# A change to a kernel

A Trainium2 kernel in Tile. Each change is traced through the code before it is run; then its result is given, and at the end why.

## The inputs

From the reference program:

~~~python
D_MODEL = 1024
BATCH = 1
SEQ = 256
DEPTH = 2
HEAD_DIM = 64
A_HEADS = 8
A_KV_HEADS = 2
B_GROUPS = ((128, 1), (512, 4), (2048, 16))
B_HEADS_PER_GROUP = 4
B_HEADS = len(B_GROUPS) * B_HEADS_PER_GROUP
GRID_W = 64
ROPE_THETA = 10000.0
Q_BLOCK = 128
N_EXPERTS = 16
N_GROUPS = 4
EXPERTS_PER_GROUP = N_EXPERTS // N_GROUPS
TOP_K = 2
D_EXPERT = 256
LN_EPS = 1e-5
RMS_EPS = 1e-6
DN_ALPHA = (2.0 * DEPTH) ** 0.25
DN_BETA = (8.0 * DEPTH) ** -0.25
A_Q = A_HEADS * HEAD_DIM
A_KV = A_KV_HEADS * HEAD_DIM
B_W = B_HEADS * HEAD_DIM
B_OUT = B_HEADS_PER_GROUP * HEAD_DIM
N_IN = A_Q + 2 * A_KV + 3 * B_W + 2 * D_MODEL
IN_SPLITS = (A_Q, A_Q + A_KV, A_Q + 2 * A_KV, A_Q + 2 * A_KV + B_W,
             A_Q + 2 * A_KV + 2 * B_W, A_Q + 2 * A_KV + 3 * B_W)
N_MEM = 256
N_BRANCH = 4
BRANCH_WIDTH = D_MODEL // N_BRANCH
IN_WIDTH = 9 * BRANCH_WIDTH
RET_HEADS = BRANCH_WIDTH // HEAD_DIM
RET_CHUNK = 128
POOL_WINDOWS = (2, 4, 8, 16)
POOL_GROUPS = len(POOL_WINDOWS)
def setup_inputs(seed=0):
    out = dict(first_inputs(seed))
    for name, value in second_inputs(seed + 1).items():
        if name != "x":
            out[name + "_2"] = value
    return out
def setup_inputs(seed=0):
    import zlib
    import numpy as np
    out = dict(_drawn_inputs(seed))
    spreads = {}
    factors = {'b_ada': 2.77,
     'q_norm_g': 8.0,
     'k_norm_g': 8.0,
     'norm_mem_g_2': 8.0,
     'ret_norm_g_2': 6.711,
     'pool_scale_2': 4.303,
     'na_q_norm_g_2': 8.0,
     'na_k_norm_g_2': 8.0,
     'na_rpb_2': 64.0,
     'mem_q_norm_g_2': 8.0,
     'mem_k_norm_g_2': 8.0,
     'norm_ffn_g_2': 2.978}
    for name, (base, spread) in spreads.items():
        noise = np.random.default_rng([zlib.crc32(name.encode()), seed]).standard_normal(out[name].shape)
        drawn = base * np.exp(spread * noise) if base else spread * noise
        out[name] = __import__('jax').numpy.asarray(drawn.astype(out[name].dtype))
    for name, factor in factors.items():
        out[name] = (out[name] * factor).astype(out[name].dtype)
    return out
~~~

## The kernel

This version passes the check below. Parts that the changes do not touch are left out, as marked.

~~~python
import math
from contextlib import ExitStack
import numpy as np
import concourse.bass as bass
import concourse.tile as tile
from concourse import mybir
F = mybir.dt.float32
R = mybir.dt.float32r
I32 = mybir.dt.int32
AF = mybir.ActivationFunctionType
OP = mybir.AluOpType
AX = mybir.AxisListType
DEPTH = 2
D = 1024
S = 256
NE = 16
FF = 2816
ALPHA = (2.0 * DEPTH) ** 0.25
LN_EPS = 1e-5
RMS_EPS = 1e-6
SLOPES = [2.0 ** (-8.0 * (h + 1) / 12) for h in range(12)]
NB8, NRAW, NHI, NLO, NT2 = 10, 4, 3, 3, 6
CV_C = 0
CV_BADA = 8
CV_MIX = CV_BADA + 96
CV_MEM = CV_MIX + 16
CV_FFN = CV_MEM + 16
CV_PSC = CV_FFN + 16
CV_RET = CV_PSC + 4
CV_NAQ = CV_RET + 4
CV_NAK = CV_NAQ + 2
CV_MQ = CV_NAK + 2
CV_MK = CV_MQ + 2
CV_N = CV_MK + 2
class Net:
    def __init__(self, tc, a, out, ctx, dbg=None):
        self.tc, self.nc, self.a, self.out = tc, tc.nc, a, out
        self.dbg_hook = dbg
        P = lambda name, bufs, **k: ctx.enter_context(tc.tile_pool(name=name, bufs=bufs, **k))
        self.const = P("const", 1)
        self.big = P("big", NB8)
        self.wr = P("wr", NRAW)
        self.wh = P("wh", NHI)
        self.wl = P("wl", NLO)
        self.sm = P("sm", 1)
        self.ps = P("ps", 1, space=bass.MemoryType.PSUM)
    def b8(self, shape, dt=F, name="b8"):
        return self.big.tile(shape, dt, name=name, tag="b8")
    def t2(self, shape, dt=F, name="t2"):
        return self.sm.tile(shape, dt, name=name, tag="t2", bufs=NT2)
    def small(self, shape, name, bufs=2, dt=F):
        return self.sm.tile(shape, dt, name=name, tag=name, bufs=bufs)
    def acc(self, name="acc"):
        return self.ps.tile([128, 512], F, name=name, tag="acc", bufs=4)
    def tp(self, name="tp"):
        return self.ps.tile([128, 512], F, name=name, tag="tp", bufs=2)
    def sb(self, name="sb"):
        return self.ps.tile([128, 512], F, name=name, tag="sb", bufs=2)
    def dbg(self, name, ap):
        if self.dbg_hook:
            self.dbg_hook(self, name, ap)
    def raw(self, pieces, shape):
        r = self.wr.tile(shape, F, name="wraw", tag="wraw")
        for sl, ap in pieces:
            self.nc.sync.dma_start(sl(r), ap)
        return r
    def split(self, pieces, shape):
        r = self.raw(pieces, shape)
        h = self.wh.tile(shape, R, name="whi", tag="whi")
        l = self.wl.tile(shape, R, name="wlo", tag="wlo")
        self.nc.scalar.copy(h, r)
        self.nc.vector.tensor_sub(l, r, h.bitcast(F))
        return h, l
    @staticmethod
    def rows(w, k0, nk, c0, nc_):
        ld = w.shape[1]
        return bass.AP(tensor=w.tensor, offset=w.offset + k0 * 128 * ld + c0,
                       ap=[[ld, 128], [128 * ld, nk], [1, nc_]])
    def wblk(self, w, k0, nk, c0, ncol):
        return self.split([(lambda t: t, self.rows(w, k0, nk, c0, ncol))], [128, nk, ncol])
    def mm3(self, ps, l, r, first, last):
        mm = self.nc.tensor.matmul
        mm(ps, l[0], r[0], start=first, stop=False)
        mm(ps, l[0], r[1], start=False, stop=False)
        mm(ps, l[1], r[0], start=False, stop=last)
    def rstd(self, var, n, eps, scale=1.0):
        nc = self.nc
        v = self.small([128, 16], "rs_v", 3)
        r = self.small([128, 16], "rs_r", 4)
        nc.vector.tensor_scalar(v[:, :n], var, scale, eps, op0=OP.mult, op1=OP.add)
        nc.gpsimd.tensor_tensor(r[:, :n], v[:, :n], self.mhalf[:, :n], op=OP.pow)
        return r[:, :n]
    def ln_stats(self, x):
        nc = self.nc
        st = self.small([128, 2, 6], "ln_st", 3)
        mv = self.small([128, 2], "ln_mv", 4)
        for k in range(2):
            nc.vector.bn_stats(st[:, k], x[:, k * 512:(k + 1) * 512])
        nc.vector.bn_aggr(mv, st)
        return mv[:, 0:1], self.rstd(mv[:, 1:2], 1, LN_EPS)
    def head_rstd(self, x, nh):
        nc = self.nc
        sq = self.t2([128, 512], name="sq")
        ss = self.small([128, 16], "ssq", 3)
        nc.scalar.activation(sq[:, :nh * 64], x, AF.Square)
        nc.vector.tensor_reduce(ss[:, :nh], sq[:, :nh * 64].rearrange("p (h d) -> p h d", d=64),
                                axis=AX.X, op=OP.add)
        return self.rstd(ss[:, :nh], nh, RMS_EPS, 1.0 / 64)
    def to_fm(self, z, scale=None, shift=None):
        nc = self.nc
        hi = self.b8([128, 8, 256], R, name="fm_hi")
        lo = self.b8([128, 8, 256], R, name="fm_lo")
        for b in range(4):
            p = self.tp()
            for i in range(2):
                for t in range(2):
                    f = 2 * b + i
                    nc.tensor.transpose(p[:, i * 256 + t * 128:i * 256 + (t + 1) * 128],
                                        z[:, t, f * 128:(f + 1) * 128], self.ident)
            fs = slice(2 * b, 2 * b + 2)
            if shift is None:
                for i in range(2):
                    f = 2 * b + i
                    nc.scalar.activation(hi[:, f], p[:, i * 256:(i + 1) * 256], AF.Copy,
                                         scale=scale[:, f:f + 1])
                for i in range(2):
                    f = 2 * b + i
                    nc.vector.scalar_tensor_tensor(lo[:, f], p[:, i * 256:(i + 1) * 256],
                                                   scale[:, f:f + 1], hi[:, f].bitcast(F),
                                                   op0=OP.mult, op1=OP.subtract)
            else:
                v = self.t2([128, 2, 256], name="fmv")
                for i in range(2):
                    f = 2 * b + i
                    nc.scalar.activation(v[:, i], p[:, i * 256:(i + 1) * 256], AF.Identity,
                                         scale=scale[:, f:f + 1], bias=shift[:, f:f + 1])
                nc.vector.tensor_copy(hi[:, fs], v)
                nc.vector.tensor_sub(lo[:, fs], v, hi[:, fs].bitcast(F))
        return hi, lo
    def proj_tm(self, x, w, c0, ncol, tok=2):
        nk = w.shape[0] // 128
        kb = 2048 // ncol
        banks = [self.acc() for _ in range(tok)]
        for k0 in range(0, nk, kb):
            n = min(kb, nk - k0)
            h, l = self.wblk(w, k0, n, c0, ncol)
            self._tm(banks, x, (h, l), k0, n, ncol, k0 == 0, k0 + n == nk)
        return banks
    def _tm(self, banks, x, hl, k0, n, ncol, first, last):
        for t, ps in enumerate(banks):
            ts = slice(t * 128, (t + 1) * 128)
            for k in range(n):
                f = k0 + k
                self.mm3(ps[:, :ncol], (x[0][:, f, ts], x[1][:, f, ts]), (hl[0][:, k], hl[1][:, k]),
                         first and k == 0, last and k == n - 1)
    def fm_bank(self, x, hl, col0, nk, nfeat=2, kf=0):
        ps = self.acc()
        for i in range(nfeat):
            cs = slice(col0 + i * 128, col0 + (i + 1) * 128)
            for k in range(nk):
                self.mm3(ps[:, i * 256:(i + 1) * 256], (hl[0][:, k, cs], hl[1][:, k, cs]),
                         (x[0][:, kf + k], x[1][:, kf + k]), k == 0, k == nk - 1)
        return ps
    def softmax2(self, s, n=2, w=256, inplace=False):
# ... lines 165 to 175 left out
        return p
    def split_to(self, hi, lo, ps, scale=None):
        nc = self.nc
        if scale is None:
            nc.scalar.copy(hi, ps)
            nc.vector.tensor_sub(lo, ps, hi.bitcast(F))
        else:
            nc.scalar.activation(hi, ps, AF.Copy, scale=scale)
            nc.vector.scalar_tensor_tensor(lo, ps, scale, hi.bitcast(F), op0=OP.mult, op1=OP.subtract)
    def setup(self):
        nc, a = self.nc, self.a
        C = lambda shape, name, dt=F: self.const.tile(shape, dt, name=name)
        self.cv = C([128, CV_N], "cv")
        self.ident = C([128, 128], "ident")
        self.x = self.b8([128, 2, D], name="x")
        nc.sync.dma_start(self.cv, a["cv"])
        nc.sync.dma_start(self.x, a["x"].rearrange("b (t p) d -> p (b t) d", p=128))
        nc.sync.dma_start(self.ident, a["k_ident"])
        self.iota = C([128, 128], "iota")
        self.tril = C([128, 128], "tril")
        self.gsel = C([128, 4, 4, 2], "gsel")
        nc.gpsimd.dma_start(self.iota, a["k_iota"])
        nc.gpsimd.dma_start(self.tril, a["k_tril"])
        nc.gpsimd.dma_start(self.gsel, a["k_gsel"])
        self.ones = C([128, 128], "ones")
        nc.vector.memset(self.ones, 1.0)
        self.mhalf = C([128, 16], "mhalf")
        nc.vector.memset(self.mhalf, -0.5)
        self.cond = C([128, 8], "cond")
        nc.scalar.activation(self.cond, self.cv[:, CV_C:CV_C + 8], AF.Silu)
        self.wrt = C([128, 8, NE], "wrt")
        nc.gpsimd.dma_start(self.wrt, self.rows(a["w_router"], 0, 8, 0, NE))
        self.rbias = C([128, NE], "rbias")
        nc.gpsimd.dma_start(self.rbias, bass.AP(tensor=a["router_bias"].tensor, offset=0,
                                                ap=[[0, 128], [1, NE]]))
    def ada_piece(self, l, pc):
        nc = self.nc
        w = self.a["w_ada"][l]
        acc = self.b8([128, 2048], name="ada_acc")
        for k in range(8):
            r = self.raw([(lambda t: t, bass.AP(tensor=w.tensor, offset=w.offset + k * 128 * 6 * D + pc * 2048,
                                                ap=[[6 * D, 128], [1, 2048]]))], [128, 2048])
            if k == 0:
                nc.vector.tensor_scalar_mul(acc, r, self.cond[:, 0:1])
            else:
                nc.vector.scalar_tensor_tensor(acc, r, self.cond[:, k:k + 1], acc, op0=OP.mult, op1=OP.add)
        return acc
    def ada_cols(self, l, acc, off, j, plus, name):
        nc = self.nc
        ps = self.tp()
        for f in range(8):
            nc.tensor.matmul(ps[:, f:f + 1], acc[:, off + f * 128:off + (f + 1) * 128],
                             self.ones[:, 0:1], start=True, stop=True)
        m = self.small([128, 8], name, 2)
        bc = CV_BADA + 48 * l + 8 * j
        nc.vector.scalar_tensor_tensor(m, ps[:, :8], float(plus), self.cv[:, bc:bc + 8],
                                       op0=OP.add, op1=OP.add)
        return m
    def ada_row(self, l, acc, off, j, scale):
        nc = self.nc
        row = self.small([128, D], "grow", 1)
        for h in range(2):
            bt = self.t2([1, 512], name="brow")
            c0 = l * 6 * D + j * D + h * 512
            nc.gpsimd.dma_start(bt, bass.AP(tensor=self.a["b_ada"].tensor, offset=c0, ap=[[512, 1], [1, 512]]))
            ps = self.tp()
            nc.tensor.matmul(ps, self.ones, acc[:, off + h * 512:off + (h + 1) * 512], start=True, stop=False)
            nc.tensor.matmul(ps, self.ones[0:1, :], bt, start=False, stop=True)
            nc.scalar.activation(row[:, h * 512:(h + 1) * 512], ps, AF.Copy, scale=float(scale))
        return row
    def bcast_row(self, dst, src, off, n):
        self.nc.gpsimd.dma_start(dst, bass.AP(tensor=src.tensor, offset=src.offset + off, ap=[[0, 128], [1, n]]))
# ... lines 248 to 261 left out
        sh2 = self.ada_cols(l, a1, 1024, 3, 0, "sh2")
        a2 = self.ada_piece(l, 2)
        sc2 = self.ada_cols(l, a2, 0, 4, 1, "sc2")
        banks = self.tm_out(self.mrg, a["w_out"][l], 8)
# ... lines 266 to 276 left out
        xb = self.b8([128, 2, D], name="xb")
        for t in range(2):
            nc.scalar.activation(xb[:, t], xm[:, t], AF.Copy, scale=float(ALPHA))
        g2 = self.ada_row(l, a2, 1024, 5, 1.0)
        banks = self.moe(l, z2, sc2, sh2, xb, g2)
# ... lines 282 to 288 left out
    def tm_out(self, x, w, nk, kb=2):
        banks = [[self.acc() for _ in range(2)] for _ in range(2)]
        for k0 in range(0, nk, kb):
# ... lines 292 to 300 left out
        return banks
    def residual(self, banks, x, g, alpha):
        nc = self.nc
        y = self.b8([128, 2, D], name="y")
# ... lines 305 to 315 left out
    def post_ln(self, y, lnr, xo):
        nc = self.nc
        for t in range(2):
            mu, rs = self.ln_stats(y[:, t])
            nc.vector.scalar_tensor_tensor(y[:, t], y[:, t], mu, lnr[:, 0], op0=OP.subtract, op1=OP.mult)
            nc.vector.scalar_tensor_tensor(xo[:, t], y[:, t], rs, lnr[:, 1], op0=OP.mult, op1=OP.add)
    def mixer(self, l, hT):
# ... lines 323 to 341 left out
        qaT = self.sm.tile([128, 4, 256], F, name="qaT", tag="s4a", bufs=1)
        kaT = self.sm.tile([128, 256], F, name="kaT", tag="kaT", bufs=1)
        qrs = []
        krs = []
        for t in range(2):
            nc.scalar.copy(va[:, t], kva[t][:, 128:256])
            for which, src, nh in ((0, qa[t][:, :512], 8), (1, kva[t][:, :128], 2)):
# ... lines 349 to 353 left out
                A = self.t2([128, nh, 64], name="ropeA")
                B = self.t2([128, nh, 32, 2], name="ropeB")
# ... lines 356 to 413 left out
        for dst, c0, sc in ((qdT, 768, 0.125), (kdT, 1536, 1.0)):
# ... lines 415 to 419 left out
        for c0, n in ((0, 512), (512, 256)):
# ... lines 421 to 425 left out
        ob = self.sm.tile([128, 2, 2, 256], R, name="ob", tag="s4b", bufs=1)
        for jp in range(2):
            o = None
            for js in range(2):
# ... lines 430 to 432 left out
                for t in range(2):
                    sb = self.sm.tile([128, 3, 256], F, name="sbias", tag="p3", bufs=2)
# ... lines 435 to 469 left out
        for b in range(2):
# ... lines 471 to 476 left out
            for i in range(2):
                ps = self.fm_bank((oa[:, 0], oa[:, 1]), hl, i * 256, 4)
                fs = slice(4 * b + 2 * i, 4 * b + 2 * i + 2)
                nc.vector.scalar_tensor_tensor(mr[:, fs], gt[0][:, fs], 1.0, ps.rearrange("p (f w) -> p f w", f=2),
                                               op0=OP.add, op1=OP.mult)
        mh = self.b8([128, 8, 256], R, name="mrg_hi")
        ml = self.b8([128, 8, 256], R, name="mrg_lo")
        hl = self.wblk(a["w_branch_b"][l], 0, 2, 0, 1024)
        for b in range(4):
            ps = self.fm_bank((ob[:, 0], ob[:, 1]), hl, b * 256, 2)
            fs = slice(2 * b, 2 * b + 2)
            m = self.t2([128, 2, 256], name="m2")
            nc.vector.scalar_tensor_tensor(m, gt[1][:, fs], 1.0, ps.rearrange("p (f w) -> p f w", f=2),
                                           op0=OP.add, op1=OP.mult)
            nc.vector.tensor_add(m, m, mr[:, fs])
            nc.scalar.copy(mh[:, fs], m)
            nc.vector.tensor_sub(ml[:, fs], m, mh[:, fs].bitcast(F))
        self.mrg = ((lambda f: mh[:, f]), (lambda f: ml[:, f]))
    def moe(self, l, z, sc2, sh2, xb, g2):
        nc, a, tc = self.nc, self.a, self.tc
        wr = self.small([128, 8, NE], "wr2", 1)
        for f in range(8):
            nc.gpsimd.tensor_scalar_mul(wr[:, f], self.wrt[:, f], sc2[:, f:f + 1])
        ps = self.tp()
        for f in range(8):
            nc.tensor.matmul(ps[:, :NE], sh2[:, f:f + 1].to_broadcast([128, 128]), self.wrt[:, f],
                             start=(f == 0), stop=(f == 7))
        br = self.small([128, NE], "br", 1)
        nc.vector.tensor_copy(br, ps[:, :NE])
        zT = self.b8([128, 8, 256], name="zT")
        for b in range(4):
            p = self.tp()
            for i in range(2):
                for t in range(2):
                    f = 2 * b + i
                    nc.tensor.transpose(p[:, i * 256 + t * 128:i * 256 + (t + 1) * 128],
                                        z[:, t, f * 128:(f + 1) * 128], self.ident)
            nc.scalar.copy(zT[:, 2 * b:2 * b + 2], p)
        lg = self.small([128, 2, NE], "lg", 1)
        ps = self.sb()
        for t in range(2):
            for f in range(8):
# ... lines 519 to 541 left out
        mem = self.small([128, 2, 4], "mem", 2)
        gm = self.small([128, 2], "gm2", 1)
        eq = self.small([128, 2, 4], "eq", 1)
        nc.vector.tensor_reduce(gm, gs, axis=AX.X, op=OP.max)
        nc.vector.tensor_tensor(eq, gs, gm[:, :, None].to_broadcast([128, 2, 4]), op=OP.is_equal)
        io4 = self.iota[:, 0:4]
        nc.vector.scalar_tensor_tensor(eq, eq, -8.0, io4[:, None, :].to_broadcast([128, 2, 4]),
                                       op0=OP.mult, op1=OP.add)
        nc.vector.tensor_reduce(gm, eq, axis=AX.X, op=OP.min)
        nc.vector.tensor_scalar_add(gm, gm, 8.0)
        nc.vector.tensor_tensor(mem, io4[:, None, :].to_broadcast([128, 2, 4]),
                                gm[:, :, None].to_broadcast([128, 2, 4]), op=OP.is_equal)
        gtt = self.small([128, 8, 4, 4], "gtt", 1)
        eqt = self.small([128, 8, 4, 4], "eqt", 1)
        so = sel[:, :, None, :].to_broadcast([128, 8, 4, 4])
        se = sel[:, :, :, None].to_broadcast([128, 8, 4, 4])
        nc.vector.tensor_tensor(gtt, so, se, op=OP.is_gt)
        nc.vector.tensor_tensor(eqt, so, se, op=OP.is_equal)
        nc.vector.tensor_mul(eqt, eqt, self.gsel[:, :, :, 0][:, None].to_broadcast([128, 8, 4, 4]))
        nc.vector.tensor_add(gtt, gtt, eqt)
        rk = self.small([128, 8, 4], "rk", 1)
        nc.vector.tensor_reduce(rk, gtt, axis=AX.X, op=OP.add)
        ch = self.small([128, 8, 4], "ch", 1)
        nc.vector.scalar_tensor_tensor(ch, rk, 1.5, mem.rearrange("p t g -> p (t g)")[:, :, None].to_broadcast([128, 8, 4]),
                                       op0=OP.is_lt, op1=OP.mult)
        nc.vector.tensor_mul(ch, ch, sg.rearrange("p t (g e) -> p (t g) e", e=4))
        cs = self.small([128, 2], "cs", 1)
        nc.vector.tensor_reduce(cs, ch.rearrange("p (t g) e -> p t (g e)", t=2), axis=AX.X, op=OP.add)
        rc = self.small([128, 2], "rc", 1)
        nc.vector.reciprocal(rc, cs)
        cw = self.small([128, 2, NE], "cw", 1)
        nc.vector.tensor_tensor(cw, ch.rearrange("p (t g) e -> p t (g e)", t=2),
                                rc[:, :, None].to_broadcast([128, 2, NE]), op=OP.mult)
        ps = self.sb()
        nc.tensor.matmul(ps[:, 0:4], self.tril, mem[:, 0], start=True, stop=True)
        nc.tensor.matmul(ps[:, 4:8], self.ones, mem[:, 0], start=True, stop=False)
        nc.tensor.matmul(ps[:, 4:8], self.tril, mem[:, 1], start=False, stop=True)
        nc.tensor.matmul(ps[:, 8:12], self.ones, mem[:, 0], start=True, stop=False)
        nc.tensor.matmul(ps[:, 8:12], self.ones, mem[:, 1], start=False, stop=True)
        pos = self.small([128, 2, 4], "pos", 2)
        nc.vector.scalar_tensor_tensor(pos, mem, -4096.0, ps[:, 0:8].rearrange("p (t g) -> p t g", t=2),
                                       op0=OP.mult, op1=OP.add)
        nc.vector.tensor_scalar_add(pos, pos, 4096.0)
        mx = self.small([128, 1], "mx", 1)
        nc.vector.tensor_reduce(mx, ps[:, 8:12], axis=AX.X, op=OP.max)
        ov = self.small([128, 1], "ov", 2, I32)
        nc.vector.tensor_scalar(ov, mx, 128.5, None, op0=OP.is_gt)
        zh = self.b8([128, 2, D], R, name="zh")
        zl = self.b8([128, 2, D], R, name="zl")
        for t in range(2):
            nc.scalar.copy(zh[:, t], z[:, t])
            nc.vector.tensor_sub(zl[:, t], z[:, t], zh[:, t].bitcast(F))
        banks = self.moe_pass(l, pos, zh, zl, sc2, sh2, cw)
        self.ov = ov
        return banks
    def expert(self, l, e, hx, cws, y, first, last):
        nc, a = self.nc, self.a
        wg, wu, wd = a["w_exp_gate"][l][e], a["w_exp_up"][l][e], a["w_exp_down"][l][e]
        ps = self.acc()
        for k0 in range(0, 8, 4):
            h, lo = self.split([((lambda t: t[:, :, 0:256]), self.rows(wg, k0, 4, 0, 256)),
                                ((lambda t: t[:, :, 256:512]), self.rows(wu, k0, 4, 0, 256))], [128, 4, 512])
            for k in range(4):
                f = k0 + k
                self.mm3(ps, (hx[0](f), hx[1](f)), (h[:, k], lo[:, k]), f == 0, f == 7)
        h, lo = self.wblk(wd, 0, 2, 0, 1024)
        si = self.t2([128, 256], name="si")
        nc.scalar.activation(si, ps[:, 0:256], AF.Silu)
        ac = self.t2([128, 256], name="ac")
        nc.vector.scalar_tensor_tensor(ac, si, cws, ps[:, 256:512], op0=OP.mult, op1=OP.mult)
        p = self.tp()
        for c in range(2):
            nc.tensor.transpose(p[:, c * 128:(c + 1) * 128], ac[:, c * 128:(c + 1) * 128], self.ident)
        at = self.small([128, 2, 2, 128], "at", 2, R)
        self.split_to(at[:, 0], at[:, 1], p[:, :256].rearrange("p (c s) -> p c s", c=2))
        for c in range(2):
            for hf in range(2):
                hs = slice(hf * 512, (hf + 1) * 512)
                self.mm3(y[hf], (at[:, 0, c], at[:, 1, c]), (h[:, c, hs], lo[:, c, hs]),
                         first and c == 0, last and c == 1)
    def moe_pass(self, l, pos, zh, zl, sc2, sh2, cw):
        nc = self.nc
        dd = self.b8([128, 2, 4, 128], R, name="dd")
        for g in range(4):
            for t in range(2):
                nc.vector.tensor_scalar(dd[:, t, g], self.iota, pos[:, t, g:g + 1], None, op0=OP.is_equal)
        hh = [self.b8([128, 4, 512], R, name="hgh") for _ in range(2)]
        hl = [self.b8([128, 4, 512], R, name="hgl") for _ in range(2)]
        for f in range(8):
            ps = self.acc()
            fs = slice(f * 128, (f + 1) * 128)
            n = 0
            for zz in (zh, zl):
                for t in range(2):
                    nc.tensor.matmul(ps, zz[:, t, fs], dd[:, t].rearrange("p g s -> p (g s)"),
                                     start=(n == 0), stop=(n == 3))
                    n += 1
            v = self.t2([128, 512], name="hv")
            nc.scalar.activation(v, ps, AF.Identity, scale=sc2[:, f:f + 1], bias=sh2[:, f:f + 1])
            nc.scalar.copy(hh[f // 4][:, f % 4], v)
            nc.vector.tensor_sub(hl[f // 4][:, f % 4], v, hh[f // 4][:, f % 4].bitcast(F))
        dT = self.b8([128, 4, 256], R, name="dT")
        for gg in range(2):
            p = self.tp()
            for i in range(2):
                for t in range(2):
                    nc.tensor.transpose(p[:, i * 256 + t * 128:i * 256 + (t + 1) * 128],
                                        dd[:, t, 2 * gg + i].bitcast(F), self.ident)
            nc.vector.tensor_copy(dT[:, 2 * gg:2 * gg + 2], p)
        ps = self.tp()
        for g in range(4):
            for t in range(2):
                nc.tensor.matmul(ps[:, g * 4:(g + 1) * 4], dd[:, t, g].bitcast(F), cw[:, t, g * 4:(g + 1) * 4],
                                 start=(t == 0), stop=(t == 1))
        cws = self.small([128, NE], "cws", 1)
        nc.vector.tensor_copy(cws, ps[:, :NE])
        ys = []
        for g in range(4):
            y = [self.sb(), self.sb()]
            gs = slice(g * 128, (g + 1) * 128)
            hx = ((lambda f: hh[f // 4][:, f % 4, gs]), (lambda f: hl[f // 4][:, f % 4, gs]))
            for i in range(4):
                e = 4 * g + i
                self.expert(l, e, hx, cws[:, e:e + 1], y, i == 0, i == 3)
            yy = self.b8([128, 2, 1024], R, name="yy")
            for hf in range(2):
                hs = slice(hf * 512, (hf + 1) * 512)
                self.split_to(yy[:, 0, hs], yy[:, 1, hs], y[hf])
            ys.append(yy)
        banks = [[self.acc() for _ in range(2)] for _ in range(2)]
        for t in range(2):
            for hf in range(2):
                n = 0
                for g in range(4):
                    for i in range(2):
                        nc.tensor.matmul(banks[t][hf], dT[:, g, t * 128:(t + 1) * 128],
                                         ys[g][:, i, hf * 512:(hf + 1) * 512], start=(n == 0), stop=(n == 7))
                        n += 1
        return banks
    def rms_z(self, x):
        nc = self.nc
        z = self.b8([128, 2, D], name="zr")
        for t in range(2):
            ss = self.small([128, 1], "rms_ss", 3)
            nc.scalar.activation(z[:, t], x[:, t], AF.Square, accum_out=ss)
            rs = self.rstd(ss, 1, RMS_EPS, 1.0 / D)
            nc.vector.tensor_scalar_mul(z[:, t], x[:, t], rs)
        return z
    def mem_kv(self, l):
        nc, a = self.nc, self.a
        m = self.b8([128, 2, D], name="mem")
        nc.gpsimd.dma_start(m, a["mem_2"].rearrange("b (t p) d -> p (b t) d", p=128))
        z = self.rms_z(m)
        mT = self.to_fm(z, self.cv[:, CV_MEM + 8 * l:CV_MEM + 8 * l + 8])
        bk = self.proj_tm(mT, a["w_mem_kv_2"][l], 0, 512)
        mkv = self.sm.tile([128, 2, 2, 256], F, name="mkv", tag="s4b", bufs=1)
        mkT, mv = mkv[:, 0], mkv[:, 1]
        p = self.tp()
        for t in range(2):
            nc.scalar.copy(mv[:, t], bk[t][:, 256:512])
            rs = self.head_rstd(bk[t][:, :256], 4)
            n = self.t2([128, 4, 64], name="mkn")
            nc.vector.tensor_mul(n, bk[t][:, :256].rearrange("p (h d) -> p h d", d=64),
                                 rs[:, :, None].to_broadcast([128, 4, 64]))
            nf = n.rearrange("p h d -> p (h d)")
            for c in range(2):
                nc.tensor.transpose(p[:, c * 256 + t * 128:c * 256 + (t + 1) * 128],
                                    nf[:, c * 128:(c + 1) * 128], self.ident)
        nc.scalar.activation(mkT, p.rearrange("p (c w) -> p c w", c=2), AF.Copy,
                             scale=self.cv[:, CV_MK + l:CV_MK + l + 1])
        return mkT, mv
    def decay(self, l):
        nc = self.nc
        x = self.small([128, 8], "dec_x", 1)
        for i, nm in enumerate(("ret_decay_fwd_2", "ret_decay_bwd_2")):
            self.bcast_row(x[:, 4 * i:4 * i + 4], self.a[nm][l], 0, 4)
        u = self.small([128, 8], "dec_u", 1)
        s = self.small([128, 8], "dec_s", 1)
        q = self.small([128, 8], "dec_q", 1)
        p = self.small([128, 8], "dec_p", 1)
        nc.vector.scalar_tensor_tensor(u, x, -1.0, x, op0=OP.mult, op1=OP.min)
        nc.scalar.activation(u, u, AF.Exp)
        nc.vector.tensor_scalar_add(s, u, 2.0)
# ... lines 725 to 737 left out
        for h in range(4):
            m = self.t2([128, 2, 256], name="dexp")
            nc.vector.tensor_scalar_mul(m, dt[:, 0], lg[:, h:h + 1])
            nc.vector.scalar_tensor_tensor(m, dt[:, 1], lg[:, 4 + h:5 + h], m, op0=OP.mult, op1=OP.add)
            nc.scalar.activation(dec[:, h], m, AF.Exp)
        return dec
    def heads_fm(self, srcs, nh, outs):
        nc = self.nc
        ns = []
        for t in range(2):
            rs = self.head_rstd(srcs[t], nh)
            n = self.t2([128, nh, 64], name="hn")
            nc.vector.tensor_mul(n, srcs[t].rearrange("p (h d) -> p h d", d=64),
                                 rs[:, :, None].to_broadcast([128, nh, 64]))
            ns.append(n.rearrange("p h d -> p (h d)"))
        for i, (dst, gain) in enumerate(outs):
            p = self.tp()
            for c in range(2):
                for t in range(2):
                    nc.tensor.transpose(p[:, c * 256 + t * 128:c * 256 + (t + 1) * 128],
                                        ns[t][:, (2 * i + c) * 128:(2 * i + c + 1) * 128], self.ident)
            nc.scalar.activation(dst, p.rearrange("p (c w) -> p c w", c=2), AF.Copy, scale=gain)
    def full_attn(self, qT, kT, v, voff, bias, oh, ol):
        nc = self.nc
        for hp in range(2):
            pr = []
            for i in range(2):
                s = self.sb()
                hs = slice(i * 64, (i + 1) * 64)
                for t in range(2):
                    nc.tensor.matmul(s[:, t * 256:(t + 1) * 256], qT[hs, hp, t * 128:(t + 1) * 128], kT[hs, hp],
                                     start=True, stop=True)
                sv = s.rearrange("p (n w) -> p n w", n=2)
                if bias is not None:
                    sx = self.t2([128, 2, 256], name="sx")
                    nc.vector.tensor_add(sx, sv, bias[:, :, 2 * hp + i])
                    sv = sx
                pr.append(self.softmax2(sv))
            o = self.acc("oat")
            for i in range(2):
                p = self.tp()
                for t in range(2):
                    for c in range(2):
                        nc.tensor.transpose(p[:, c * 256 + t * 128:c * 256 + (t + 1) * 128],
                                            pr[i][:, t, c * 128:(c + 1) * 128], self.ident)
                pt = self.t2([128, 2, 256], name="pt")
                nc.scalar.copy(pt, p.rearrange("p (c q) -> p c q", c=2))
                for c in range(2):
                    h = 2 * hp + i
                    nc.tensor.matmul(o[i * 64:(i + 1) * 64, :256], v[:, c, voff + h * 64:voff + (h + 1) * 64],
                                     pt[:, c], start=(c == 0), stop=(c == 1))
            self.split_to(oh[:, hp], ol[:, hp], o[:, :256])
    def block2(self, l):
        nc, a = self.nc, self.a
# ... lines 792 to 803 left out
        for t in range(2):
            v = bk[t].rearrange("p (h d) -> p h d", d=64)
            A = self.t2([128, 8, 64], name="rotA")
            B = self.t2([128, 8, 64], name="rotB")
# ... lines 808 to 828 left out
        banks = [self.acc() for _ in range(2)]
        for k0 in (0, 4):
# ... lines 831 to 842 left out
        for h in range(4):
# ... lines 844 to 851 left out
            for t in range(2):
                for m in range(2):
                    nc.tensor.matmul(ro[:, t * 256 + h * 64:t * 256 + (h + 1) * 64], wt[:, m, t * 128:(t + 1) * 128],
                                     rvp[:, m, h * 64:(h + 1) * 64], start=(m == 0), stop=(m == 1))
        p = self.tp()
        for t in range(2):
            src = ro[:, t * 256:(t + 1) * 256]
# ... lines 859 to 864 left out
            for c in range(2):
                nc.tensor.transpose(p[:, c * 256 + t * 128:c * 256 + (t + 1) * 128],
                                    uf[:, c * 128:(c + 1) * 128], self.ident)
        for c in range(2):
            self.split_to(bh[:, 0, c], bl[:, 0, c], p[:, c * 256:(c + 1) * 256],
                          self.rgain[:, 2 * l + c:2 * l + c + 1])
        band = self.b8([128, 2, 4, 256], name="band")
# ... lines 872 to 874 left out
        for g in range(4):
            hs = slice((g % 2) * 64, (g % 2 + 1) * 64)
            nc.gpsimd.dma_start(pw[hs, g // 2, hs], a["pool_w_2"][l][g])
        for c in range(2):
            po = self.sb()
            for i in range(2):
                g = 2 * c + i
# ... lines 882 to 884 left out
            pf = self.t2([128, 256], name="pf")
            nc.scalar.copy(pf, po[:, :256])
            pm = self.sb()
            nc.tensor.matmul(pm[:, :256], pw[:, c], pf, start=True, stop=True)
            self.split_to(bh[:, 1, c], bl[:, 1, c], pm[:, :256],
                          self.cv[:, CV_PSC + 2 * l + c:CV_PSC + 2 * l + c + 1])
        bias = self.b8([128, 2, 4, 256], name="nab")
        nc.gpsimd.dma_start(bias, a["rpb"][l])
        msk = self.t2([128, 2, 256], name="namask")
        nc.gpsimd.dma_start(msk, a["k_namask"])
        for h in range(4):
            nc.gpsimd.tensor_add(bias[:, :, h], bias[:, :, h], msk)
        bk = self.proj_tm(hT, w, 1280, 512)
        nqT = self.t2([128, 2, 256], name="nqT")
# ... lines 899 to 902 left out
        for t in range(2):
            nc.scalar.copy(nv[:, t], bk[t][:, :256])
        mqT = self.t2([128, 2, 256], name="mqT")
        self.heads_fm([bk[t][:, 256:512] for t in range(2)], 4, [(mqT, self.gq8[:, 2 + l:3 + l])])
        self.full_attn(nqT, nkT, nv, 0, bias, bh[:, 2], bl[:, 2])
        self.full_attn(mqT, mkT, mv, 0, None, bh[:, 3], bl[:, 3])
        mh = self.b8([128, 8, 256], R, name="mrg_hi")
# ... lines 910 to 912 left out
        for n in range(4):
            gt = self.b8([128, 8, 256], name="gate")
            gts.append(gt)
            for b in range(4):
                hl = self.wblk(a["w_gate_2"][l], 0, 8, n * D + b * 256, 256)
                ps = self.fm_bank(hT, hl, 0, 8)
                nc.scalar.activation(gt[:, 2 * b:2 * b + 2], ps, AF.Tanh, scale=0.5)
        for n in range(4):
            hl = self.wblk(a["w_branch_2"][l][n], 0, 2, 0, 1024)
            for b in range(4):
                ps = self.fm_bank((bh[:, n], bl[:, n]), hl, b * 256, 2)
                fs = slice(2 * b, 2 * b + 2)
                m = self.t2([128, 2, 256], name="m2")
                dst = mr[:, fs] if n == 0 else m
                nc.vector.scalar_tensor_tensor(dst, gts[n][:, fs], 1.0, ps.rearrange("p (f w) -> p f w", f=2),
                                               op0=OP.add, op1=OP.mult)
                if n:
                    nc.vector.tensor_add(mr[:, fs], mr[:, fs], m)
                if n == 3:
                    nc.scalar.copy(mh[:, fs], mr[:, fs])
                    nc.vector.tensor_sub(ml[:, fs], mr[:, fs], mh[:, fs].bitcast(F))
        banks = self.tm_out(((lambda f: mh[:, f]), (lambda f: ml[:, f])), a["w_out_2"][l], 8)
        xm = self.b8([128, 2, D], name="xm2")
        for t in range(2):
            for h in range(2):
                hs = slice(h * 512, (h + 1) * 512)
                nc.vector.scalar_tensor_tensor(xm[:, t, hs], banks[t][h], 0.5, x[:, t, hs], op0=OP.mult, op1=OP.add)
        self.dbg(f"x2m{l}", xm)
        z = self.rms_z(xm)
        hT = self.to_fm(z, self.cv[:, CV_FFN + 8 * l:CV_FFN + 8 * l + 8])
        ah = [self.b8([128, 8, 256], R, name="act_hi") for _ in range(3)]
        al = [self.b8([128, 8, 256], R, name="act_lo") for _ in range(3)]
        w = a["w_ffn_in_2"][l]
        for b in range(11):
            ha = self.wblk(w, 0, 8, b * 256, 256)
            pa = self.fm_bank(hT, ha, 0, 8)
            hg = self.wblk(w, 0, 8, FF + b * 256, 256)
            pg = self.fm_bank(hT, hg, 0, 8)
            sa = self.t2([128, 512], name="sa")
            nc.scalar.activation(sa, pa, AF.Silu)
            nc.vector.tensor_mul(sa, sa, pg)
            f0 = 2 * b
            o = slice(f0 % 8, f0 % 8 + 2)
            sv = sa.rearrange("p (f w) -> p f w", f=2)
            nc.scalar.copy(ah[f0 // 8][:, o], sv)
            nc.vector.tensor_sub(al[f0 // 8][:, o], sv, ah[f0 // 8][:, o].bitcast(F))
        banks = self.tm_out(((lambda f: ah[f // 8][:, f % 8]), (lambda f: al[f // 8][:, f % 8])),
                            a["w_ffn_out_2"][l], 22)
        xo = self.b8([128, 2, D], name="x")
        for t in range(2):
            for h in range(2):
                hs = slice(h * 512, (h + 1) * 512)
                nc.vector.tensor_add(xo[:, t, hs], banks[t][h], xm[:, t, hs])
                if l == DEPTH - 1:
                    nc.sync.dma_start(self.out.rearrange("b (t p) d -> p (b t) d", p=128)[:, t, hs], xo[:, t, hs])
        self.x = xo
        self.dbg(f"x2f{l}", xo)
    def run(self, stop=99):
        nc = self.nc
        self.setup()
        self.gq8 = self.const.tile([128, 4], F, name="gq8")
        nc.vector.tensor_scalar_mul(self.gq8[:, 0:2], self.cv[:, CV_NAQ:CV_NAQ + 2], 0.125)
        nc.vector.tensor_scalar_mul(self.gq8[:, 2:4], self.cv[:, CV_MQ:CV_MQ + 2], 0.125)
        self.rgain = self.const.tile([128, 4], F, name="rgain")
        nc.vector.tensor_scalar_mul(self.rgain, self.cv[:, CV_RET:CV_RET + 4], 0.5)
        n = 0
        for blk in (self.block1, self.block2):
            for l in range(DEPTH):
                if n < stop:
                    blk(l)
                n += 1
def _constants():
    f = np.float32
    p = np.arange(S)
    row, col = (p // 64).astype(f), (p % 64).astype(f)
    inv = (np.float32(10000.0) ** (-np.arange(0, 32, 2, dtype=f) / np.float32(32))).astype(f)
    ang = np.concatenate([row[:, None] * inv, col[:, None] * inv], -1).astype(f)
    co, si = np.cos(ang).astype(f), np.sin(ang).astype(f)
    cc = np.repeat(co, 2, -1)
    ss = np.stack([-si, si], -1).reshape(S, 64)
    tok = lambda t: np.ascontiguousarray(t.reshape(2, 128, *t.shape[1:]).swapaxes(0, 1), dtype=f)
    rope = tok(np.stack([cc, ss], 1))
    inv = (np.float32(10000.0) ** (-np.arange(32, dtype=f) / np.float32(32))).astype(f)
    ang = (p.astype(f)[:, None] * inv[None, :]).astype(f)
    co, si = np.cos(ang).astype(f), np.sin(ang).astype(f)
    rot = tok(np.stack([np.concatenate([co, co], -1), np.concatenate([-si, si], -1)], 1))
    d = np.abs(p[:, None] - p[None, :])
    ds = []
    for win, dil in ((128, 1), (512, 4), (2048, 16)):
        ok = (d % dil == 0) & (d <= dil * (win // (2 * dil)))
        ds.append(np.where(ok, d, 1e30).astype(f))
    dist = tok(np.stack(ds, 1))
    up = (p[None, :] - p[:, None]).astype(f)
    steps = np.ascontiguousarray(tok(np.stack([np.maximum(up, 0), np.maximum(-up, 0)], 1)).swapaxes(1, 2))
    bands = []
    for win in (2, 4, 8, 16):
        h = win // 2
        lo, hi = np.clip(p - h, 0, S), np.clip(p + h, 0, S)
        m = ((p[:, None] >= lo[None]) & (p[:, None] < hi[None])).astype(f) / (hi - lo)[None].astype(f)
        bands.append(m - np.eye(S, dtype=f))
    band = tok(np.stack(bands, 1))
    c = p % 64
# ... lines 1015 to 1020 left out
    return {
        "k_ident": np.eye(128, dtype=f), "k_iota": np.tile(k.astype(f), (128, 1)),
# ... lines 1023 to 1025 left out
def _lay_out(inp):
    c = lambda v: np.ascontiguousarray(v).reshape(-1, 128).T
    two = lambda v: np.concatenate([v, v]).reshape(-1, 128).T
    cols = [c(inp["c"]), c(inp["b_ada"])]
    cols += [c(inp[k]) for k in ("norm_mix_g_2", "norm_mem_g_2", "norm_ffn_g_2", "pool_scale_2", "ret_norm_g_2")]
# ... lines 1031 to 1038 left out
    for k in ("x", "w_ada", "b_ada", "w_in", "q_norm_g", "k_norm_g", "w_branch_a", "w_branch_b", "w_out",
              "ln1_g", "ln1_b", "w_router", "router_bias", "w_exp_gate", "w_exp_up", "w_exp_down", "ln2_g", "ln2_b",
              "mem_2", "w_in_2", "w_gate_2", "ret_decay_fwd_2", "ret_decay_bwd_2", "pool_w_2", "w_mem_kv_2",
              "w_branch_2", "w_out_2", "w_ffn_in_2", "w_ffn_out_2"):
        arr[k] = np.ascontiguousarray(inp[k])
    arr.update(_constants())
    return arr
def kernel(**inputs):
    import concourse.bacc as bacc
    from concourse.bass_utils import run_bass_kernel_spmd
    arrays = _lay_out({k: np.asarray(v) for k, v in inputs.items()})
    nc = bacc.Bacc("TRN2", target_bir_lowering=False, num_devices=1)
    aps = {k: nc.dram_tensor("in_" + k, v.shape, mybir.dt.from_np(v.dtype), kind="ExternalInput").ap()
           for k, v in arrays.items()}
    out = nc.dram_tensor("out", (1, S, D), F, kind="ExternalOutput").ap()
    with tile.TileContext(nc) as tc, ExitStack() as ctx:
        Net(tc, aps, out, ctx).run()
    r = run_bass_kernel_spmd(nc, [{"in_" + k: v for k, v in arrays.items()}], core_ids=[0])
    return r.results[0]["out"]
~~~

## The check

Each version is built for the chip and then run in the instruction-level simulator with its race detector on. The run must end, and the outputs must be finite and agree with the reference within bounds. A version can fail by a data race, a semaphore race, a deadlock, NaN or inf, wrong values, a read of memory that it has not written, or a refusal by the build. The simulator fills memory that was never written with NaN and refuses most reads of bytes that still belong to an earlier tile. Tile gives a tile its slot at its first write; tiles of one tag take their slots in the order in which the code first writes them, while other ready work may be reordered; a deadlock over slots is found when the kernel is built. The race detector takes semaphore waits and drains, with what follows from them, as order. Queue order serves between TensorE's matmuls and transposes, except in the row-tile case below; on another engine it does not order a compute instruction's write after an earlier compute instruction's read, whatever the distance. It also counts as data races, when nothing orders them, two engines on one PSUM bank and 32-partition quadrant, reads included; two matmuls from different row tiles of one tiling mode into one bank and quadrant; and two Pool instructions in which different Q7 cores both read or both write the same 16 partitions, the cores being counted from each operand's start partition. A wait on an engine's compute instruction covers its earlier compute instructions. Most reads of SBUF or PSUM bytes last written under another tensor's name are refused, padding included.

## Change 1, to the kernel above

~~~diff
--- before.py
+++ after.py
@@ -591,9 +591,7 @@
         for t in range(2):
             nc.scalar.copy(zh[:, t], z[:, t])
             nc.vector.tensor_sub(zl[:, t], z[:, t], zh[:, t].bitcast(F))
-        banks = self.moe_pass(l, pos, zh, zl, sc2, sh2, cw)
-        self.ov = ov
-        return banks
+        return self.moe_pass(l, pos, z, zh, zl, sc2, sh2, cw, ov, xb, g2)
     def expert(self, l, e, hx, cws, y, first, last):
         nc, a = self.nc, self.a
         wg, wu, wd = a["w_exp_gate"][l][e], a["w_exp_up"][l][e], a["w_exp_down"][l][e]
@@ -619,7 +617,7 @@
                 hs = slice(hf * 512, (hf + 1) * 512)
                 self.mm3(y[hf], (at[:, 0, c], at[:, 1, c]), (h[:, c, hs], lo[:, c, hs]),
                          first and c == 0, last and c == 1)
-    def moe_pass(self, l, pos, zh, zl, sc2, sh2, cw):
+    def moe_pass(self, l, pos, z, zh, zl, sc2, sh2, cw, ov, xb, g2):
         nc = self.nc
         dd = self.b8([128, 2, 4, 128], R, name="dd")
         for g in range(4):
@@ -640,14 +638,15 @@
             nc.scalar.activation(v, ps, AF.Identity, scale=sc2[:, f:f + 1], bias=sh2[:, f:f + 1])
             nc.scalar.copy(hh[f // 4][:, f % 4], v)
             nc.vector.tensor_sub(hl[f // 4][:, f % 4], v, hh[f // 4][:, f % 4].bitcast(F))
-        dT = self.b8([128, 4, 256], R, name="dT")
+        dT = []
         for gg in range(2):
             p = self.tp()
             for i in range(2):
                 for t in range(2):
                     nc.tensor.transpose(p[:, i * 256 + t * 128:i * 256 + (t + 1) * 128],
                                         dd[:, t, 2 * gg + i].bitcast(F), self.ident)
-            nc.vector.tensor_copy(dT[:, 2 * gg:2 * gg + 2], p)
+            dT.append(self.t2([128, 2, 256], R, name="dT"))
+            nc.vector.tensor_copy(dT[gg], p.rearrange("p (g w) -> p g w", g=2))
         ps = self.tp()
         for g in range(4):
             for t in range(2):
@@ -668,16 +667,64 @@
                 hs = slice(hf * 512, (hf + 1) * 512)
                 self.split_to(yy[:, 0, hs], yy[:, 1, hs], y[hf])
             ys.append(yy)
+        flag = nc.values_load(ov[0:1, 0:1], min_val=0, max_val=1)
+        with self.tc.If(flag > 0):
+            self.moe_rest(l, pos, z, sc2, sh2, cw, xb, g2)
         banks = [[self.acc() for _ in range(2)] for _ in range(2)]
         for t in range(2):
             for hf in range(2):
                 n = 0
                 for g in range(4):
                     for i in range(2):
-                        nc.tensor.matmul(banks[t][hf], dT[:, g, t * 128:(t + 1) * 128],
+                        nc.tensor.matmul(banks[t][hf], dT[g // 2][:, g % 2, t * 128:(t + 1) * 128],
                                          ys[g][:, i, hf * 512:(hf + 1) * 512], start=(n == 0), stop=(n == 7))
                         n += 1
         return banks
+    def moe_rest(self, l, pos, z, sc2, sh2, cw, xb, g2):
+        nc = self.nc
+        p2 = self.small([128, 2, 4], "pos2", 1)
+        nc.vector.tensor_scalar_add(p2, pos, -128.0)
+        for g in range(4):
+            dd = self.t2([128, 2, 128], name="dd2")
+            for t in range(2):
+                nc.vector.tensor_scalar(dd[:, t], self.iota, p2[:, t, g:g + 1], None, op0=OP.is_equal)
+            hx = self.b8([128, 2, 8, 128], R, name="hx2")
+            for f in range(8):
+                ps = self.acc()
+                fs = slice(f * 128, (f + 1) * 128)
+                for t in range(2):
+                    nc.tensor.matmul(ps[:, :128], z[:, t, fs], dd[:, t], start=(t == 0), stop=(t == 1))
+                v = self.t2([128, 128], name="hv2")
+                nc.scalar.activation(v, ps[:, :128], AF.Identity, scale=sc2[:, f:f + 1], bias=sh2[:, f:f + 1])
+                nc.scalar.copy(hx[:, 0, f], v)
+                nc.vector.tensor_sub(hx[:, 1, f], v, hx[:, 0, f].bitcast(F))
+            p = self.tp()
+            for t in range(2):
+                nc.tensor.transpose(p[:, t * 128:(t + 1) * 128], dd[:, t], self.ident)
+            dT = self.t2([128, 256], R, name="dT2")
+            nc.vector.tensor_copy(dT, p[:, :256])
+            p = self.tp()
+            for t in range(2):
+                nc.tensor.matmul(p[:, :4], dd[:, t], cw[:, t, g * 4:(g + 1) * 4], start=(t == 0), stop=(t == 1))
+            cws = self.small([128, 4], "cws2", 1)
+            nc.vector.tensor_copy(cws, p[:, :4])
+            y = [self.sb(), self.sb()]
+            for i in range(4):
+                self.expert(l, 4 * g + i, ((lambda f: hx[:, 0, f]), (lambda f: hx[:, 1, f])), cws[:, i:i + 1], y,
+                            i == 0, i == 3)
+            yy = self.b8([128, 2, 1024], R, name="yy2")
+            for hf in range(2):
+                hs = slice(hf * 512, (hf + 1) * 512)
+                self.split_to(yy[:, 0, hs], yy[:, 1, hs], y[hf])
+            for t in range(2):
+                for hf in range(2):
+                    hs = slice(hf * 512, (hf + 1) * 512)
+                    ps = self.acc()
+                    for i in range(2):
+                        nc.tensor.matmul(ps, dT[:, t * 128:(t + 1) * 128], yy[:, i, hs], start=(i == 0), stop=(i == 1))
+                    m = self.t2([128, 512], name="gm")
+                    nc.vector.tensor_mul(m, ps, g2[:, hs])
+                    nc.vector.tensor_add(xb[:, t, hs], xb[:, t, hs], m)
     def rms_z(self, x):
         nc = self.nc
         z = self.b8([128, 2, D], name="zr")
~~~

### Trace

**Step 1. Hunks in order.**
- `moe` tail: the call gains `z`, `ov`, `xb`, `g2`. `self.ov = ov` goes, and the banks are returned directly.
- `moe_pass` signature: matches the new eleven-argument call.
- `dT`: one 8 KiB-slot `b8` tile [128,4,256] R becomes two `t2` tiles [128,2,256] R of 2 KiB each, written from two `tp` banks.
- After the four groups: `values_load` of `ov[0:1, 0:1]`, then a `tc.If` around `moe_rest`. The combine indexes `dT[g // 2][:, g % 2, ...]`.
- `moe_rest`: new tags `pos2` and `cws2`. It uses tags `t2`, `b8`, `acc`, `tp`, `sb`, the weight pools and the `at` tag, and updates `xb` in place.

**Step 2. Removed attribute.** Does any reader of `self.ov` remain? None appears in the printed lines. Lines 282 to 288, right after `banks = self.moe(...)`, are left out, so a reader there cannot be excluded and is not assumed.

**Step 3. `b8` slots, 10 of them.** `z` now lives until the If, so is there still room?
- Before the change, when the fourth `yy` is first written, the live tiles are `xb`, `dT`, yy×4, which is 6.
- After it, `dT` has left the tag and `z` has entered: `xb`, `z`, yy×4, again 6.
- Earlier, during the gather: `xb`, `z`, `zh`, `zl`, `dd`, hh×2, hl×2 is 9. `yy` 0 takes the tenth slot.
- `yy` 1 needs one of `zh`, `zl` or `dd` freed. `zh` and `zl` end with the f=7 gather, and `dd` ends with the `cws` matmuls. All three come before the experts in the code and wait for no later `b8` tile.
- `zT` serves only the router logits as far as printed, and precedes `zh`. Lines 519 to 541 are partly hidden.

The exchange is one for one.

**Step 4. `b8` inside the If.** hh and hl end with group 3's experts, so `xb`, `z` and yy×4 hold 6. `hx2` and `yy2` per group add 2. For g=1, `hx2` may overlap the previous `yy2`, still at most 9. `hx2` of group g is read last by expert i=3, and `yy2` by the matmuls that follow. No tile waits on one written later.

**Step 5. `t2`, 6 slots.** The two `dT` tiles are held until the combine, leaving 4.
- Main experts: `si` is read by `ac`, and `ac` by the two transposes. Two slots per expert, freed without needing another `t2` tile.
- `moe_rest`, g=0: `dd2` takes one. `hv2` passes eight times, each freed by its copy and subtraction. `dT2` takes one, and `dd2` ends after the 4-column matmuls.
- Then `si`, `ac` peak at 2+1+2 = 5, or 6 with `dd2` unreleased. `gm` follows four times. Group 3 repeats this.

The peak fits, and a wait is always on an earlier reader.

**Step 6. PSUM.**
- `acc` has 4 buffers: `moe_rest` uses one at a time, and the final four `banks` are first written after the If.
- `tp` has 2: the transpose result, the `cws` result, then one per expert, each evacuated by a copy.
- `sb` has 2: a `y` pair per group, released by `split_to` in the main loop before the next pair.

Could two engines share a bank? Each tile is a whole bank, and Tile orders cross-engine accesses within a tensor. The 4-column group is one start/stop pair. Expert accumulations on `y[hf]` start at i=0, c=0 and stop at i=3, c=1, with nothing else in the bank. The Trainium skill's PSUM page warns that a second `first_mm` in an open bank clears bits; no such opening occurs.

**Step 7. Shapes and dtypes of the new operands.**
- `p.rearrange("p (g w) -> p g w", g=2)` is [128,2,256], matching `dT[gg]`. Column i·256+t·128 goes to `[gg][:, i, t*128:]`. With g=2·gg+i, `dT[g // 2][:, g % 2, t*128:(t+1)*128]` is exactly the old block: g=0 gives tile 0 row 0, g=3 gives tile 1 row 1.
- The combine is R by R, and `tensor_copy` wrote `dT` as R.
- In `moe_rest`, `z` with `dd2` is fp32 by fp32. The transpose takes fp32 `dd2` and fp32 `ident`. `dT2`, `hx2` and `yy2` are written as R and meet R operands.
- `tensor_mul(m, ps, g2[:, hs])` has one PSUM input, allowed on VectorE. All operands start at partition 0, so the quadrant hang the VectorE page describes has no trigger. No GpSimd compute instruction is added.

**Step 8. Who writes what is first read.**
- `ov` is written by `tensor_scalar(ov, mx, 128.5, None, op0=OP.is_gt)` into int32, giving 0 or 1, which agrees with `max_val=1`. Tile tracks the load as a read of `ov`.
- `g2` comes from `ada_row`, whose two `activation` calls fill all 1024 columns. Its `grow` tag has one buffer, and its only printed call after block 1's moe starts belongs to the next layer.
- `xb` is filled for both t before `moe`. `pos` has 8 columns written by `scalar_tensor_tensor`. `cw` is written in full. `sc2` and `sh2` have bufs 2, and no next instance precedes the If.

Nothing unwritten is read.

**Step 9. The branch and values.** With the flag 0, `xb` stays as before and only the `dT` location differs, bit for bit the same sums. With the flag 1, rows at positions 128 to 255 get indicator 1 through `p2 = pos - 128`. Non-members sit at 4096 or more, hence at least 3968 in `p2`, and never match `iota`. The expert result is scattered, times `g2`, into `xb`, which later bears the residual; lines 282 to 288 that combine them are hidden. The old version passed without that path, so if hidden lines do not use the flag, either no overflow arises or its loss lies within the bounds, and adding the missing rows moves towards the reference.

Is `tc.If(flag > 0)` a legal form? It has the shape of `tc.If(rv < n)`. Contents are scheduled as one unit, and every tile made inside has its last reader inside, so no slot crosses the edge. The tiles that span it (`yy`×4, `dT`×2, `xb`) are written before it, and so are `g2` and the const tiles. The Trainium skill does not say how a register load is checked.

**Step 10. Space.** Growth is two small tags, 32 and 16 bytes of data per partition before padding. The total cannot be formed from printed lines, so no sum is attempted.

**Step 11. Weighing.** No fault followed from any step. The riskiest new access is `z` held to the If while the four `yy` take `b8` slots. `dT.append(self.t2([128, 2, 256], R, name="dT"))` closes it by taking `dT` out of that tag. What remains open is a hidden reader of `self.ov` and the branch's handling by the builder. The forecast is that the version should pass.

Verdict before the run: it passes the check (chance of passing: 76 in 100).

### Result

The version deadlocked.

~~~text
DeadlockException: Deadlock detected!
Tile dec_l_14360 (needed by I-14361, InstTensorScalarPtr from kernel.py::781) is waiting for a slot of tag 'dec_l' (without tag= or offset=, a tile's tag is its name) of pool 'sm' (bufs=1); all of that tag's slots are held by dec_l_10420.
Tile dd2_3622 (needed by I-3619, BassTileConditionalBlock from kernel.py::671) is waiting for a slot of tag 't2' of pool 'sm' (bufs=6); only 2 of that tag's slots are held (by dT_2485, dT_2492), but this control-flow block can't start until as many are free as its body uses.
If the tiles on a line above must be live at the same time, raise bufs= for their tag or give some of them another tag.
  line 1101, in kernel: with tile.TileContext(nc) as tc, ExitStack() as ctx:
~~~

## Why change 1 failed

Another version passed the same check. Against the failing version (the hunks that bear on the fault; 2 others are left out):

~~~diff
--- before.py
+++ after.py
@@ -681,50 +682,62 @@
                         n += 1
         return banks
     def moe_rest(self, l, pos, z, sc2, sh2, cw, xb, g2):
-        nc = self.nc
+        nc, a = self.nc, self.a
+        mm = nc.tensor.matmul
         p2 = self.small([128, 2, 4], "pos2", 1)
         nc.vector.tensor_scalar_add(p2, pos, -128.0)
+        wt = self.b8([128, 2048], name="rest_w")
+        hy = self.b8([128, 2, 1024], name="rest_hy")
+        hx = hy[:, 0].rearrange("p (f s) -> p f s", f=8)
+        y2 = hy[:, 1]
+        dd = self.t2([128, 2, 128], name="rest_d")
+        dT = self.t2([128, 256], name="rest_dT")
+        v = self.t2([128, 512], name="rest_v")
+        ac = self.t2([128, 2, 256], name="rest_a")
+        cws = self.small([128, 4], "cws2", 1)
+        pa, pt, y = self.acc(), self.tp(), [self.sb(), self.sb()]
+        wv = wt.rearrange("p (k c) -> p k c", k=4)
         for g in range(4):
-            dd = self.t2([128, 2, 128], name="dd2")
             for t in range(2):
                 nc.vector.tensor_scalar(dd[:, t], self.iota, p2[:, t, g:g + 1], None, op0=OP.is_equal)
-            hx = self.b8([128, 2, 8, 128], R, name="hx2")
             for f in range(8):
-                ps = self.acc()
-                fs = slice(f * 128, (f + 1) * 128)
-                for t in range(2):
-                    nc.tensor.matmul(ps[:, :128], z[:, t, fs], dd[:, t], start=(t == 0), stop=(t == 1))
-                v = self.t2([128, 128], name="hv2")
-                nc.scalar.activation(v, ps[:, :128], AF.Identity, scale=sc2[:, f:f + 1], bias=sh2[:, f:f + 1])
-                nc.scalar.copy(hx[:, 0, f], v)
-                nc.vector.tensor_sub(hx[:, 1, f], v, hx[:, 0, f].bitcast(F))
-            p = self.tp()
+                for t in range(2):
+                    mm(pa[:, :128], z[:, t, f * 128:(f + 1) * 128], dd[:, t], start=(t == 0), stop=(t == 1))
+                nc.scalar.activation(hx[:, f], pa[:, :128], AF.Identity, scale=sc2[:, f:f + 1], bias=sh2[:, f:f + 1])
             for t in range(2):
-                nc.tensor.transpose(p[:, t * 128:(t + 1) * 128], dd[:, t], self.ident)
-            dT = self.t2([128, 256], R, name="dT2")
-            nc.vector.tensor_copy(dT, p[:, :256])
-            p = self.tp()
+                nc.tensor.transpose(pt[:, t * 128:(t + 1) * 128], dd[:, t], self.ident)
+            nc.vector.tensor_copy(dT, pt[:, :256])
             for t in range(2):
-                nc.tensor.matmul(p[:, :4], dd[:, t], cw[:, t, g * 4:(g + 1) * 4], start=(t == 0), stop=(t == 1))
-            cws = self.small([128, 4], "cws2", 1)
-            nc.vector.tensor_copy(cws, p[:, :4])
-            y = [self.sb(), self.sb()]
+                mm(pt[:, :4], dd[:, t], cw[:, t, g * 4:(g + 1) * 4], start=(t == 0), stop=(t == 1))
+            nc.vector.tensor_copy(cws, pt[:, :4])
             for i in range(4):
-                self.expert(l, 4 * g + i, ((lambda f: hx[:, 0, f]), (lambda f: hx[:, 1, f])), cws[:, i:i + 1], y,
-                            i == 0, i == 3)
-            yy = self.b8([128, 2, 1024], R, name="yy2")
+                e = 4 * g + i
+                for k0 in range(0, 8, 4):
+                    for c0, w in ((0, a["w_exp_gate"]), (256, a["w_exp_up"])):
+                        nc.sync.dma_start(wv[:, :, c0:c0 + 256], self.rows(w[l][e], k0, 4, 0, 256))
+                    for k in range(4):
+                        f = k0 + k
+                        mm(pa, hx[:, f], wv[:, k], start=(f == 0), stop=(f == 7))
+                nc.scalar.activation(ac[:, 0], pa[:, 0:256], AF.Silu)
+                nc.vector.scalar_tensor_tensor(ac[:, 0], ac[:, 0], cws[:, i:i + 1], pa[:, 256:512],
+                                               op0=OP.mult, op1=OP.mult)
+                for c in range(2):
+                    nc.tensor.transpose(pt[:, c * 128:(c + 1) * 128], ac[:, 0, c * 128:(c + 1) * 128], self.ident)
+                nc.vector.tensor_copy(ac[:, 1], pt[:, :256])
+                nc.sync.dma_start(wt.rearrange("p (k c) -> p k c", k=2), self.rows(a["w_exp_down"][l][e], 0, 2, 0, 1024))
+                for c in range(2):
+                    for hf in range(2):
+                        mm(y[hf], ac[:, 1, c * 128:(c + 1) * 128],
+                           wt[:, c * 1024 + hf * 512:c * 1024 + (hf + 1) * 512],
+                           start=(i == 0 and c == 0), stop=(i == 3 and c == 1))
             for hf in range(2):
-                hs = slice(hf * 512, (hf + 1) * 512)
-                self.split_to(yy[:, 0, hs], yy[:, 1, hs], y[hf])
+                nc.scalar.copy(y2[:, hf * 512:(hf + 1) * 512], y[hf])
             for t in range(2):
                 for hf in range(2):
                     hs = slice(hf * 512, (hf + 1) * 512)
-                    ps = self.acc()
-                    for i in range(2):
-                        nc.tensor.matmul(ps, dT[:, t * 128:(t + 1) * 128], yy[:, i, hs], start=(i == 0), stop=(i == 1))
-                    m = self.t2([128, 512], name="gm")
-                    nc.vector.tensor_mul(m, ps, g2[:, hs])
-                    nc.vector.tensor_add(xb[:, t, hs], xb[:, t, hs], m)
+                    mm(pa, dT[:, t * 128:(t + 1) * 128], y2[:, hs], start=True, stop=True)
+                    nc.vector.tensor_mul(v, pa, g2[:, hs])
+                    nc.vector.tensor_add(xb[:, t, hs], xb[:, t, hs], v)
     def rms_z(self, x):
         nc = self.nc
         z = self.b8([128, 2, D], name="zr")
~~~

The message's second line states the deciding rule: the control-flow block "can't start until as many are free as its body uses". Tag `t2` has 6 slots. `dT_2485` and `dT_2492`, made by `dT.append(self.t2([128, 2, 256], R, name="dT"))`, hold 2, leaving 4. Their last readers are the combine matmuls printed after `with self.tc.If(flag > 0):`.

Those matmuls write `acc` tiles that come after the body's `acc` tiles, and same-tag first writes keep code order. The combine therefore waits for the block, and the block waits for the slots `dT` holds.

The body makes 22 `t2` tiles per group: 1 `dd2`, 8 `hv2`, 1 `dT2`, 4 each of `si` and `ac`, 4 `gm`. The block's demand must exceed 4; the exact count is not printed.

The `dec_l` line is likely a consequence: `dec_l_10420` is held in a decay whose `dexp` tiles are `t2` tiles queued behind `dd2`.

The repair's `moe_rest` makes four `t2` tiles once: `rest_d`, `rest_dT`, `rest_v`, `rest_a`. Four plus two held is 6, so the block can start, a cure of the cycle. It also drops `self.expert` there, and so `si` and `ac`.

The earlier passing kernel shows no `If` in its printed lines, and its `dT` was in `b8`.

On a chip. The build stops while the instructions are being ordered, so no program exists and nothing reaches a chip.

The trace in hindsight. Step 5 went wrong. It counted live tiles as if the body shared slots one at a time: "The peak fits, and a wait is always on an earlier reader". Its 5 or 6 includes the two `dT` tiles, so it allowed the body only 3 or 4 slots by liveness. It never asked what the conditional block must have free before its first instruction.

Step 9 noted "The tiles that span it (`yy`×4, `dT`×2, `xb`) are written before it" and said contents are "scheduled as one unit", yet did not join the two facts. The printed code showed 22 `t2` tiles per group against 4 free slots, with the readers of `dT` only after the block.

Step 9's "no slot crosses the edge" holds for the tiles made inside, but it says nothing of the slots held across the block by tiles made before it. Step 4 reasoned the same way for `b8`: 6 held, 8 made in the body. Whether that tag also falls short is not run. Step 11 named `z` as the riskiest access, and counted moving `dT` into `t2` as a closure when it took the slots the block needed.

To carry over. When a `tc.If` is put between a tile's write and a later reader that has to wait for the block, subtract the slots held across it by tiles that the body does not use (here `dT`) from that tag's `bufs` and compare the rest with the slots the whole body uses, not with a hand-traced live peak.
